# A change to a kernel

A Trainium2 kernel in raw Bass. Each change is traced through the code before it is run; then its result is given, and at the end why.

## The inputs

From the reference program:

~~~python
D_MODEL = 1024
BATCH = 1
SEQ = 256
DEPTH = 2
N_EVEN = (DEPTH + 1) // 2
N_ODD = DEPTH // 2
MEM_LEN = 256
NORM_EPS = 1e-6
MLA_HEADS = 8
MLA_NOPE = 64
MLA_ROPE = 32
MLA_QK = MLA_NOPE + MLA_ROPE
MLA_V = 64
MLA_Q_RANK = 384
MLA_KV_RANK = 256
ROPE_BASE = 10000.0
Q_BLOCK = 128
RW_HEADS = 8
RW_HEAD = 64
RW_DIM = RW_HEADS * RW_HEAD
RW_DECAY_LORA = 64
RW_AAA_LORA = 64
RW_GATE_LORA = 128
RW_LN_EPS = 64e-5
MLA_IN = MLA_Q_RANK + MLA_KV_RANK + MLA_ROPE
RW_IN = 3 * RW_DIM + RW_DECAY_LORA + RW_AAA_LORA + RW_GATE_LORA
EVEN_IN = MLA_IN + RW_IN
EVEN_MIX = MLA_HEADS * MLA_V + RW_DIM
SSM_INNER = 2 * D_MODEL
SSM_HEAD = 64
SSM_HEADS = SSM_INNER // SSM_HEAD
SSM_GROUPS = 4
SSM_STATE = 128
SSM_CONV = 4
SSM_CHUNK = 256
SSM_CONV_DIM = SSM_INNER + 2 * SSM_GROUPS * SSM_STATE
ODD_IN = SSM_INNER + SSM_CONV_DIM + SSM_HEADS
X_HEADS = 4
X_HEAD = 128
X_DIM = X_HEADS * X_HEAD
FFN_HIDDEN = -((-8 * D_MODEL) // (3 * 256)) * 256
EPS = 1e-6
CONV_WIDTH = 4
LRU_BLOCKS = 8
def setup_inputs(seed=0):
    out = dict(first_inputs(seed))
    for name, value in second_inputs(seed + 1).items():
        if name != "x":
            out[name + "_2"] = value
    return out
def setup_inputs(seed=0):
    import zlib
    import numpy as np
    out = dict(_drawn_inputs(seed))
    spreads = {}
    factors = {'mla_q_norm': 3.19,
     'mla_q_hnorm': 3.383,
     'mla_k_hnorm': 4.449,
     'xa_norm_x': 3.919,
     'xa_norm_mem': 2.769,
     'xa_q_hnorm': 3.499,
     'xa_k_hnorm': 3.944,
     'ln_mix_2': 2.69,
     'ln_ffn_2': 2.677,
     'e_lru_b_a_2': 8.0,
     'e_lru_b_i_2': 4.09,
     'e_q_norm_2': 8.0,
     'e_k_norm_2': 8.0,
     'e_sinks_2': 24.368,
     'o_out_norm_2': 21.594}
    for name, (base, spread) in spreads.items():
        noise = np.random.default_rng([zlib.crc32(name.encode()), seed]).standard_normal(out[name].shape)
        drawn = base * np.exp(spread * noise) if base else spread * noise
        out[name] = jnp.asarray(drawn.astype(out[name].dtype))
    for name, factor in factors.items():
        out[name] = (out[name] * factor).astype(out[name].dtype)
    return out
~~~

## The kernel

This version passes the check below. Parts that the changes do not touch are left out, as marked.

~~~python
from contextlib import ExitStack
import numpy as np
import concourse.bass as bass
from concourse import mybir
F32 = mybir.dt.float32
F32R = mybir.dt.float32r
I32 = mybir.dt.int32
U32 = mybir.dt.uint32
ALU = mybir.AluOpType
ACT = mybir.ActivationFunctionType
AX = mybir.AxisListType.X
P = 128
T = 256
TT = T // P
D = 1024
KD = D // P
# ... lines 17 to 28 left out
def shape_constants():
# ... lines 30 to 56 left out
    at, where = 0, {}
    for name, a in parts.items():
        where[name] = (at, a.shape[1])
# ... lines 60 to 65 stand in the diff
    def enter(self, stage):
        self.sem, self.count = self.new_semaphore(f"{stage}_{self.engine}_done"), 0
    def tick(self):
        self.count += 1
        return self.sem, 1
    def at(self):
        return self.sem, self.count
class Bank:
    def __init__(self, ap):
        self.ap, self.free = ap, None
class Slot:
    def __init__(self, ap, low, sem):
        self.ap, self.low, self.sem, self.loads, self.free, self.lent = ap, low, sem, 0, None, False
def build(nc, a, out, stages=None):
    with ExitStack() as ctx:
        def new_semaphore(name):
            return ctx.enter_context(nc.semaphore(name))
        def sb(name, cols, dt=F32):
            return ctx.enter_context(nc.sbuf_tensor(name, [P, cols], dt))
        consts = sb("consts", CONSTANTS.shape[1])
        h_sb = sb("h", TT * D)
        xT_base = nc.sbuf_base
        xT_sb = sb("xT", KD * T)
        memT_sb = sb("memT", KD * T)
# ... lines 90 to 99 stand in the diff
        h = h_sb[:].rearrange("p (t d) -> p t d", t=TT)
        xT = xT_sb[:].rearrange("p (k t) -> p k t", t=T)
# ... lines 102 to 104 left out
        x_parts = (x_high, x_low)
        PIECES, PIECE = 6, 1024
# ... lines 107 to 126 left out
        def room(cols, dt=F32):
# ... lines 128 to 144 left out
        V, S, M, G = (Lane(new_semaphore, n) for n in ("vector", "scalar", "tensor", "gpsimd"))
        block = ctx.enter_context(nc.Block())
# ... lines 147 to 154 left out
        def enter(stage, keep=0):
# ... lines 156 to 159 left out
            def _(dve):
                for due in unseen(dve, before):
                    dve.wait_ge(*due)
            @block.scalar
            def _(act):
                for due in unseen(act, before):
                    act.wait_ge(*due)
            @block.tensor
            def _(pe):
                for due in unseen(pe, before):
                    pe.wait_ge(*due)
            @block.gpsimd
            def _(pool):
                for due in unseen(pool, before):
# ... lines 174 to 189 stand in the diff
                    @block.sync
                    def _(sp):
                        sp.dma_start(dst, src, allow_slow_non_contiguous=True).then_inc(self.sem, 16)
                    return dst
                @block.gpsimd
                def _(pool):
# ... lines 196 to 204 stand in the diff
            while slots[slot_turn[0] % SLOTS].lent:
# ... lines 206 to 208 left out
        def load_weights(src, shape3):
            slot = take_slot()
            n = shape3[1] * shape3[2]
            view = slot.ap[0:shape3[0], 0:n].rearrange("p (k n) -> p k n", n=shape3[2])
            low = slot.low[0:shape3[0], 0:n].rearrange("p (k n) -> p k n", n=shape3[2])
            @block.sync
            def _(sp):
                for due in unseen(sp, slot.free):
                    sp.wait_ge(*due)
                sp.dma_start(view, src.rearrange("(k p) n -> p k n", p=shape3[0])).then_inc(slot.sem, 16)
            slot.loads += 1
            return slot, view, low, (slot.sem, 16 * slot.loads)
        def transpose_tiles(src, n_k, ready, dst, gain=None, gain_ready=None):
# ... lines 222 to 295 left out
            def _(pool):
                for due in unseen(pool, ready):
                    pool.wait_ge(*due)
                pool.tensor_tensor(x, x, const("minus_half")[:, 0:n], ALU.pow).then_inc(*G.tick())
            return G.at()
        def row_rstd(src, n, ready, eps=EPS):
# ... lines 302 to 313 left out
            def _(dve):
                dve.wait_ge(*summed)
                dve.tensor_scalar(rstd, rstd, 1.0 / n, eps, ALU.mult, ALU.add).then_inc(*V.tick())
            return rstd, reciprocal_root(rstd, TT, V.at())
        def norm_rows(src, n, ready, eps=EPS):
            rstd, have = row_rstd(src, n, ready, eps)
            scaled = room3(TT, n)
# ... lines 321 to 326 left out
            return scaled, V.at()
        def norm_turned(src, n, ready, dst, gain, gain_ready):
            scaled, have = norm_rows(src, n, ready)
# ... lines 330 to 340 stand in the diff
                    def _(pe):
                        for due in unseen(pe, bank.free, ready, landed):
# ... lines 343 to 350 left out
        def split_piece(view, low_view, shape, landed, after=None):
            at = piece_turn[0] % PIECES
            piece_turn[0] += 1
            n_p, n_k, n = shape
            high = piece_ring[0:n_p, at * PIECE:at * PIECE + n_k * n].rearrange("p (k n) -> p k n", n=n)
            @block.scalar
            def _(act):
                for due in unseen(act, landed, piece_free[at], after):
                    act.wait_ge(*due)
                act.copy(high, view).then_inc(*S.tick())
# ... lines 361 to 364 left out
                    def _(dve):
                        dve.wait_ge(*rounded)
                        dve.tensor_tensor(low_view, view, high.bitcast(F32), ALU.subtract).then_inc(*V.tick())
                    return V.at()
                @block.gpsimd
                def _(pool):
                    pool.wait_ge(*rounded)
                    pool.tensor_tensor(low_view, view, high.bitcast(F32), ALU.subtract).then_inc(*G.tick())
# ... lines 373 to 379 left out
        def project_parts(lhs, n_k, w, n_cols, ready, take, first_col=0, after=None, during={}):
            rows = P
# ... lines 382 to 434 left out
            def _(act):
                act.wait_ge(*have)
                act.copy(turned_sb[0:n, :], bank.ap[0:n, 0:T]).then_inc(*S.tick())
# ... lines 438 to 449 left out
            def _(dve):
                dve.wait_ge(*have)
                dve.tensor_copy(dst, bank2.ap[:, 0:TT * n].rearrange("p (t n) -> p t n", t=TT)).then_inc(*V.tick())
# ... lines 453 to 460 left out
                    def _(act):
                        act.wait_ge(*mark)
                        act.copy(dst[:, t, c0:c0 + n], ps).then_inc(*S.tick())
                    return S.at()
                @block.vector
                def _(dve):
                    dve.wait_ge(*mark)
                    dve.tensor_copy(dst[:, t, c0:c0 + n], ps).then_inc(*V.tick())
# ... lines 469 to 472 left out
            def _(dve):
                dve.wait_ge(*mark)
                dve.tensor_tensor(h[:, t, c0:c0 + n], h[:, t, c0:c0 + n], ps, ALU.add).then_inc(*V.tick())
# ... lines 476 to 514 left out
        def attention(q, k, v, heads, d, dv, scale, y, ready, mask=None, causal=False, sink=None):
# ... lines 516 to 709 left out
        def mla_and_rwkv():
            QR, KVR, RO, NO, HD = 384, 256, 32, 64, 96
            H = 8
# ... lines 713 to 734 stand in the diff
            cqT = room(3 * T).rearrange("p (k t) -> p k t", t=T)
            ckvT = room(2 * T).rearrange("p (k t) -> p k t", t=T)
            q = room3(TT, H * HD)
            kv = room3(TT, H * 128)
# ... lines 739 to 742 left out
# ... lines 743 to 749 stand in the diff
# ... lines 750 to 761 left out
                dve.tensor_scalar(tables[0], ang, np.pi / 2, None, ALU.add).then_inc(*V.tick())
                dve.wait_ge(*V.at())
                dve.tensor_scalar(turns, tables[0], np.pi, -TWO_PI, ALU.is_gt, ALU.mult).then_inc(*V.tick())
# ... lines 765 to 771 left out
            def _(act):
                act.wait_ge(*reduced)
                for x in tables:
                    act.activation(x, x, ACT.Sin).then_inc(*S.tick())
            rope_ready = S.at()
            before_norms = top[0]
# ... lines 778 to 791 stand in the diff
# ... lines 792 to 813 left out
            rwkv(proj[:, :, MI:IN], y[:, :, RW:2 * RW], keep, loaded)
            y_have = both()
            turned = transpose_split(y, KD, y_have, *x_parts, None, None)
# ... lines 817 to 823 stand in the diff
            def _(sp):
                for due in unseen(sp, have, slot.free):
                    sp.wait_ge(*due)
# ... lines 827 to 832 left out
            rows = {n: par.rows(a[n][0], RW) for n in names}
            r_k = par.rows(a["rw_r_k"][0].rearrange("h n -> (h n)"), RW)
            return (par, rows, r_k, w2a2, g2, dead_rows), mu, slot
        def rwkv_shift(p, have, par, mu, mu_slot):
            slot = take_slot()
# ... lines 838 to 842 left out
            def _(dve):
                for due in unseen(dve, slot.free):
                    dve.wait_ge(*due)
                dve.memset(prev[0:1, 0, :], 0.0).then_inc(*V.tick())
# ... lines 847 to 869 left out
        def rwkv(p, y, keep, loaded):
            RW, H, N = 512, 8, 64
# ... lines 872 to 928 left out
            def _(act):
                act.wait_ge(*have)
                act.activation(decay, decay, ACT.Sigmoid).then_inc(*S.tick())
                act.activation(lr, lr, ACT.Sigmoid).then_inc(*S.tick())
# ... lines 933 to 956 left out
            def _(dve):
                dve.wait_ge(*root)
                dve.tensor_tensor(by_head(kk), by_head(kk), norm.unsqueeze(2).to_broadcast([P, TT * H, N]),
                                  ALU.mult).then_inc(*V.tick())
# ... lines 961 to 984 left out
            def _(act):
                act.wait_ge(*excl)
                act.activation(scratch, scratch, ACT.Exp).then_inc(*S.tick())
# ... lines 988 to 1001 left out
            def _(act):
                act.wait_ge(*have)
                act.activation(carry[0:N, :], bank.ap[0:N, 0:H], ACT.Exp).then_inc(*S.tick())
# ... lines 1005 to 1119 left out
                    def _(act):
                        act.wait_ge(*have)
                        act.copy(w["rhs"], bank.ap[:, 0:256]).then_inc(*S.tick())
# ... lines 1123 to 1136 left out
                    def _(act):
                        act.wait_ge(*have)
                        act.copy(w["sa"], bank.ap[:, 0:256]).then_inc(*S.tick())
# ... lines 1140 to 1164 left out
                    def _(act):
                        act.wait_ge(*have)
                        act.copy(y[:, t, hv], bank.ap[:, 0:256]).then_inc(*S.tick())
# ... lines 1168 to 1275 left out
        def conv_project(w, first_col, n_tiles, taps, bias, params_ready, ready, func, finish, turned_by=project_turned):
# ... lines 1277 to 1321 left out
            def _(act):
                act.wait_ge(*have)
                act.activation(e, e, ACT.Exp, scale=-1.0).then_inc(*S.tick())
            have = S.at()
            @block.vector
            def _(dve):
                dve.wait_ge(*have)
                dve.tensor_scalar(w, e, 1.0, None, ALU.add).then_inc(*V.tick())
            have = V.at()
            @block.scalar
            def _(act):
                act.wait_ge(*have)
                act.activation(lw, w, ACT.Ln).then_inc(*S.tick())
# ... lines 1335 to 1351 left out
            return V.at()
# ... lines 1353 to 1373 stand in the diff
            x_at = top[0] - TT * INNER
# ... lines 1375 to 1377 left out
            def finish(i, squash, done, free, keep_mark):
# ... lines 1379 to 1383 left out
                def turn():
# ... lines 1385 to 1394 left out
                    def _(act):
                        act.wait_ge(*turned)
                        act.copy(x[:, :, i * P:(i + 1) * P], bank.ap[:, 0:T].rearrange("p (t n) -> p t n", t=TT)).then_inc(*S.tick())
                    bank.free = S.at()
# ... lines 1399 to 1405 stand in the diff
            wide = lambda r: r.unsqueeze(1).to_broadcast([P, TT, NH])
            made = {}
            def step_sizes():
                @block.vector
                def _(dve):
                    for due in unseen(dve, dt_have):
                        dve.wait_ge(*due)
                    dve.tensor_tensor(dt, dt, wide(dtb), ALU.add).then_inc(*V.tick())
                @block.scalar
                def _(act):
                    act.activation(alog, alog, ACT.Exp).then_inc(*S.tick())
# ... lines 1417 to 1436 left out
            xh = lambda ap, t: ap[:, t, :].rearrange("p (h n) -> p h n", n=HDM)
# ... lines 1438 to 1443 left out
            scaled = G.at()
# ... lines 1445 to 1469 left out
                def _(act):
                    act.wait_ge(*have)
                    act.copy(cb[g], bank.ap[:, 0:384]).then_inc(*S.tick())
# ... lines 1473 to 1503 left out
                def _(act):
                    act.wait_ge(*have)
                    act.activation(seg[b], seg[b], ACT.Exp).then_inc(*S.tick())
# ... lines 1507 to 1564 left out
            def _(dve):
                dve.wait_ge(*summed)
                dve.tensor_scalar(r, r, 1.0 / 512, EPS, ALU.mult, ALU.add).then_inc(*V.tick())
            root = reciprocal_root(r, TT * GR, V.at())
            @block.vector
            def _(dve):
                dve.wait_ge(*root)
                dve.tensor_tensor(y8, y8, r.unsqueeze(2).to_broadcast([P, TT * GR, 512]), ALU.mult).then_inc(*V.tick())
# ... lines 1573 to 1577 left out
        def cumulate(x, n, ready):
# ... lines 1579 to 1590 left out
            def _(dve):
                dve.wait_ge(*have)
                dve.tensor_copy(cum, bank.ap[:, 0:2 * n].rearrange("p (t n) -> p t n", t=TT)).then_inc(*V.tick())
# ... lines 1594 to 1606 left out
            def _(dve):
                dve.wait_ge(*have)
                dve.tensor_copy(cumT[0:n, :], bank.ap[0:n, 0:T]).then_inc(*V.tick())
            bank.free = V.at()
# ... lines 1611 to 1622 stand in the diff
            y = room3(TT, H * N)
            yT = room(4 * T).rearrange("p (k t) -> p k t", t=T)
# ... lines 1625 to 1638 stand in the diff
            parts = {}
            for t in range(TT):
                kt = kv[:, t, 0:H * N].rearrange("p (h n) -> p h n", n=N)
# ... lines 1642 to 1646 left out
            turned = transpose_tiles(y, 4, have, yT)
# ... lines 1648 to 1654 stand in the diff
            def _(dve):
                dve.wait_ge(*have)
                for t in range(TT):
# ... lines 1658 to 1666 stand in the diff
            hh, hl = ([split_room(f"{stage}_hidden{j}_{part}", T) for j in range(4)] for part in ("high", "low"))
# ... lines 1668 to 1674 stand in the diff
            down_landed = [new_semaphore(f"{stage}_down{b}_landed") for b in range(2)]
            up_done, silu_done, product_done, hh_done, hl_done, down_done = (
                new_semaphore(f"{stage}_{n}_done") for n in ("up", "silu", "product", "hidden_high", "hidden_low", "down"))
            up_high, up_low, down_high, down_low = (
                new_semaphore(f"{stage}_{n}_done") for n in ("up_high", "up_low", "down_high", "down_low"))
# ... lines 1680 to 1816 left out
        def experts_by_tile():
            E, FE, C = 8, 3584, 512
# ... lines 1819 to 1830 stand in the diff
            n_tiles_cell = room(4, I32)
# ... lines 1832 to 1834 left out
            rows = room3(TT, D)
# ... lines 1836 to 1838 left out
            def _(dve):
# ... lines 1840 to 1846 stand in the diff
                dve.wait_ge(*par_row.landed())
                dve.tensor_tensor(rows, rows, g_row.unsqueeze(1).to_broadcast([P, TT, D]), ALU.mult).then_inc(*V.tick())
# ... lines 1849 to 1854 left out
            def _(pe):
                for due in unseen(pe, bank.free):
                    pe.wait_ge(*due)
                pe.wait_ge(*normed)
# ... lines 1859 to 1878 left out
            def _(act):
                act.wait_ge(*have)
                act.activation(w2, w2, ACT.Exp).then_inc(*S.tick())
# ... lines 1882 to 1984 left out
            SLOTS_HERE = 7
# ... lines 1986 to 2195 left out
                dve.memset(hid[:, 0:1], 0.0).then_inc(*V.tick())
# ... lines 2197 to 2215 stand in the diff
            def _(dve):
                dve.memset(blocks_a, 0.0).then_inc(*V.tick())
                dve.memset(blocks_i, 0.0).then_inc(*V.tick())
            zeroed = V.at()
# ... lines 2220 to 2226 stand in the diff
                    par_blocks.load(dst[r, :, r], src.rearrange("(i two) p q -> two p i q", two=2)[half])
# ... lines 2228 to 2234 stand in the diff
            x = room3(NT4, T)
            gate = room3(NT4, T)
# ... lines 2237 to 2243 stand in the diff
            scratch = room(HK * N).rearrange("p (n m) -> p n m", m=N)
            halves = [room(HK * 32).rearrange("p (n m) -> p n m", m=32) for _ in range(2)]
            view = [qkv[:, t, :].rearrange("p (n m) -> p n m", m=N) for t in range(TT)]
            for t in range(TT):
# ... lines 2248 to 2250 left out
                            for n in ("rope_cos", "rope_sin"))
# ... lines 2252 to 2258 stand in the diff
                def _(act):
                    act.wait_ge(*mark)
                    act.activation(gate[:, i, :], ps, ACT.Gelu_apprx_tanh).then_inc(*S.tick())
# ... lines 2262 to 2265 left out
            for i in range(NT4):
                bank = take_bank()
                @block.tensor
                def _(pe):
                    for due in unseen(pe, bank.free, x_ready, qkv_have):
                        pe.wait_ge(*due)
                    pe.wait_ge(*par_blocks.landed())
# ... lines 2273 to 2313 left out
            def _(act):
                act.wait_ge(*have)
                act.activation(root, root, ACT.Sqrt).then_inc(*S.tick())
            have = S.at()
            @block.vector
            def _(dve):
# ... lines 2320 to 2327 left out
                dve.tensor_tensor(yT[:, 0:NT4, :], x, gate, ALU.mult).then_inc(*V.tick())
            lru_ready = V.at()
            have = attention(lambda t, i: view[t][:, i, :], lambda t, i: view[t][:, H + i // (H // KVH), :],
                             lambda t, i: view[t][:, HK + i // (H // KVH), :], H, N, N, N ** -0.5,
                             lambda i: y[:, :, i * N:(i + 1) * N], rotated, mask=const("band"), causal=True, sink=sinks)
            turned = transpose_tiles(y, 4, have, yT[:, NT4:KD, :])
# ... lines 2334 to 2348 stand in the diff
            small = {n: room3(TT, H) for n in ("log_decay", "beta", "cum", "grow", "to_end")}
# ... lines 2350 to 2356 stand in the diff
                def turn():
# ... lines 2358 to 2367 left out
                    def _(act):
                        act.wait_ge(*turned)
                        act.copy(qkv[:, :, i * P:(i + 1) * P], bank.ap[:, 0:T].rearrange("p (t n) -> p t n", t=TT)).then_inc(*S.tick())
                    bank.free = S.at()
# ... lines 2372 to 2378 stand in the diff
            ld, beta, cum, grow, to_end = (small[n] for n in ("log_decay", "beta", "cum", "grow", "to_end"))
            wide = lambda r: r.unsqueeze(1).to_broadcast([P, TT, H])
            made = {}
            def log_decays():
                @block.vector
                def _(dve):
                    for due in unseen(dve, small_have):
                        dve.wait_ge(*due)
                    dve.tensor_tensor(ld, gab[:, :, W:W + H], wide(dtb), ALU.add).then_inc(*V.tick())
                have = softplus(ld, soft, V.at())
                @block.scalar
                def _(act):
                    for due in unseen(act, small_have):
                        act.wait_ge(*due)
                    act.activation(alog, alog, ACT.Exp).then_inc(*S.tick())
# ... lines 2394 to 2406 left out
                def _(act):
                    act.wait_ge(*mark)
                    act.activation(gab[:, t, c0:c0 + n], ps, ACT.Silu).then_inc(*S.tick())
# ... lines 2410 to 2494 left out
            for t in range(TT):
# ... lines 2496 to 2523 left out
                    def _(act):
                        act.wait_ge(*have)
                        act.activation(w["DT"], w["DT"], ACT.Exp).then_inc(*S.tick())
# ... lines 2527 to 2574 left out
                for g, w in enumerate(groups):
# ... lines 2576 to 2647 left out
                    if t:
                        have = S.at()
                        @block.vector
                        def _(dve):
# ... lines 2652 to 2655 left out
                            dve.tensor_tensor(y[:, t, cols], y[:, t, cols], w["rhs"], ALU.add).then_inc(*V.tick())
# ... lines 2657 to 2669 left out
            y_have = V.at()
# ... lines 2671 to 2698 stand in the diff
            def src(which, c):
# ... lines 2700 to 2703 left out
        def dense_src(which, c):
            if which == "down":
                return a["e_ffn_w_down_2"][0][bass.ds(c, 256), :]
            return a[f"e_ffn_w_{which}_2"][0][:, bass.ds(c, 256)]
# ... lines 2708 to 2734 stand in the diff
        def _(sp):
            for due in unseen(sp, last):
                sp.wait_ge(*due)
            sp.dma_start(out[0].rearrange("(t p) d -> p t d", p=P), h).then_inc(stored, 16)
            sp.wait_ge(stored, 16)
def kernel(**inputs):
    from concourse import bacc
# ... lines 2742 to 2748 stand in the diff
    out = nc.dram_tensor("out", (1, T, D), F32, kind="ExternalOutput").ap()
# ... lines 2750 to 2752 left out
~~~

## The check

Each version is built for the chip and then run in the instruction-level simulator with its race detector on. The run must end, and the outputs must be finite and agree with the reference within bounds. A version can fail by a data race, a semaphore race, a deadlock, NaN or inf, wrong values, a read of memory that it has not written, or a refusal by the build. The simulator fills memory that was never written with NaN and refuses most reads of bytes that still belong to an earlier tile. The race detector takes semaphore waits and drains, with what follows from them, as order. Queue order serves between TensorE's matmuls and transposes, except in the row-tile case below; on another engine it does not order a compute instruction's write after an earlier compute instruction's read, whatever the distance. It also counts as data races, when nothing orders them, two engines on one PSUM bank and 32-partition quadrant, reads included; two matmuls from different row tiles of one tiling mode into one bank and quadrant; and two Pool instructions in which different Q7 cores both read or both write the same 16 partitions, the cores being counted from each operand's start partition. A wait on an engine's compute instruction covers its earlier compute instructions. Most reads of SBUF or PSUM bytes last written under another tensor's name are refused, padding included.

## Change 1, to the kernel above

~~~diff
--- before.py
+++ after.py
@@ -60,6 +60,32 @@
         at += a.shape[1]
     return np.concatenate([np.asarray(a, np.float32) for a in parts.values()], 1), where
 CONSTANTS, CONST_AT = shape_constants()
+COLUMN_PARAMS = [
+    ("ev_norm", 0, 1024), ("mla_q_norm", 0, 384), ("mla_kv_norm", 0, 256), ("xa_norm_x", 0, 1024), ("xa_norm_mem", 0, 1024),
+    ("ffn_norm", 0, 1024), ("od_norm", 0, 1024), ("ssm_conv_w", 0, 4 * 3072), ("ssm_conv_b", 0, 3072), ("ssm_gnorm", 0, 2048),
+    ("xa_norm_x", 1, 1024), ("xa_norm_mem", 1, 1024), ("ffn_norm", 1, 1024), ("ln_mix_2", 0, 1024), ("ln_mix_2", 1, 1024),
+    ("ln_ffn_2", 0, 1024), ("ln_ffn_2", 1, 1024), ("e_lru_conv_w_2", 0, 4 * 512), ("e_lru_conv_b_2", 0, 512),
+    ("e_lru_b_a_2", 0, 512), ("e_lru_b_i_2", 0, 512), ("e_lru_lambda_2", 0, 512), ("o_conv_w_2", 0, 4 * 3072),
+]
+ROW_PARAMS = [
+    ("mla_q_hnorm", 0, 96), ("mla_k_hnorm", 0, 96), ("xa_q_hnorm", 0, 128), ("xa_k_hnorm", 0, 128), ("xa_q_hnorm", 1, 128),
+    ("xa_k_hnorm", 1, 128), ("ssm_dt_bias", 0, 32), ("ssm_a_log", 0, 32), ("ssm_d", 0, 32), ("e_q_norm_2", 0, 64),
+    ("e_k_norm_2", 0, 64), ("e_sinks_2", 0, 8), ("o_a_log_2", 0, 8), ("o_dt_bias_2", 0, 8), ("o_out_norm_2", 0, 128),
+]
+def places(table, each):
+    at, where = 0, {}
+    for name, layer, n in table:
+        where[name, layer] = (at, n // each)
+        at += n // each
+    return where, at
+COLUMN_AT, COLUMNS = places(COLUMN_PARAMS, P)
+ROUTER_AT, COLUMNS = COLUMNS, COLUMNS + KD * 8
+ROW_AT, ROWS = places(ROW_PARAMS, 1)
+def laid_out_params(inputs):
+    cols = [np.asarray(inputs[name][layer]).reshape(-1, P).T for name, layer, _ in COLUMN_PARAMS]
+    cols.append(np.asarray(inputs["o_router_2"][0]).reshape(KD, P, 8).transpose(1, 0, 2).reshape(P, KD * 8))
+    rows = [np.asarray(inputs[name][layer]).reshape(1, -1) for name, layer, _ in ROW_PARAMS]
+    return np.concatenate(cols, 1), np.concatenate(rows, 1)
 class Lane:
     def __init__(self, new_semaphore, engine):
         self.new_semaphore, self.engine, self.sem, self.count = new_semaphore, engine, None, 0
@@ -90,10 +116,16 @@
         ring_base = nc.sbuf_base
         ring = sb("ring", SLOTS * SLOT)
         ring_low = nc.alloc_sbuf_tensor_at("ring_low", [P, SLOTS * SLOT], F32R, offset=ring_base)
-        SMALL = 1560
+        SMALL = COLUMNS + ROWS + TT
         small = sb("small_tensors", SMALL)
-        small_top = [0]
-        ARENA = 27040 - SMALL
+        params_landed = new_semaphore("params_landed"), 3 * 16
+        def column_param(name, layer=0):
+            at, n = COLUMN_AT[name, layer]
+            return small[:, at:at + n]
+        def row_param(name, layer=0):
+            at, n = ROW_AT[name, layer]
+            return small[:, COLUMNS + at:COLUMNS + at + n]
+        ARENA = (27040 - SMALL) // 8 * 8
         arena_base = nc.sbuf_base
         arena = sb("arena", ARENA)
         psum = ctx.enter_context(nc.psum_tensor("banks", [P, BANKS * BANK], F32))
@@ -174,16 +206,8 @@
                     pool.wait_ge(*due)
             top[0] = keep
         class Params:
-            def __init__(self, stage, local=False, by_sync=None):
-                self.sem, self.loads, self.local = new_semaphore(f"{stage}_params_landed"), 0, local
-                self.by_sync = not local if by_sync is None else by_sync
-            def space(self, cols, dt=F32):
-                if self.local:
-                    return room(cols, dt)
-                ap = small[:, small_top[0]:small_top[0] + cols]
-                small_top[0] += cols
-                assert small_top[0] <= SMALL, small_top[0]
-                return ap if dt == F32 else ap.bitcast(dt)
+            def __init__(self, stage, by_sync=False):
+                self.sem, self.loads, self.by_sync = new_semaphore(f"{stage}_params_landed"), 0, by_sync
             def load(self, dst, src):
                 self.loads += 1
                 if self.by_sync:
@@ -196,9 +220,7 @@
                     pool.dma_start(dst, src, allow_slow_non_contiguous=True).then_inc(self.sem, 16)
                 return dst
             def rows(self, src, n):
-                return self.load(self.space(n), src.partition_broadcast(P))
-            def cols(self, src, n):
-                return self.load(self.space(n // P), src.rearrange("(k p) -> p k", p=P))
+                return self.load(room(n), src.partition_broadcast(P))
             def landed(self):
                 return self.sem, 16 * self.loads
         def take_slot():
@@ -330,11 +352,15 @@
             if not isinstance(dst, tuple):
                 return transpose_tiles(scaled, n // P, have, dst, gain, gain_ready)
             return transpose_split(scaled, n // P, have, *dst, gain, gain_ready)
-        def project(lhs, n_k, w, n_cols, ready, take, first_col=0, rows=P):
+        def project(lhs, n_k, w, n_cols, ready, take, first_col=0, rows=P, loaded=None):
             chunk = 512 if n_k <= 8 else 256
             for c0 in range(0, n_cols, chunk):
                 n = min(chunk, n_cols - c0)
-                slot, view, _, landed = load_weights(w[:, first_col + c0:first_col + c0 + n], (rows, n_k, n))
+                if loaded is None:
+                    slot, view, _, landed = load_weights(w[:, first_col + c0:first_col + c0 + n], (rows, n_k, n))
+                else:
+                    slot, view, _, landed = loaded
+                    view = view[:, :, c0:c0 + n]
                 for t in range(TT):
                     bank = take_bank()
                     @block.tensor
@@ -713,22 +739,30 @@
             RW = 512
             MI = QR + KVR + RO
             IN = MI + 3 * RW + 256
-            par = Params("mix0")
-            g_in = par.cols(a["ev_norm"][0], D)
-            g_q = par.cols(a["mla_q_norm"][0], QR)
-            g_kv = par.cols(a["mla_kv_norm"][0], KVR)
-            gh_q = par.rows(a["mla_q_hnorm"][0], HD)
-            gh_k = par.rows(a["mla_k_hnorm"][0], HD)
-            pos = par.load(par.space(TT, I32), a["positions"][0].rearrange("(t p) -> p t", p=P))
-            yield
+            g_in, g_q, g_kv = (column_param(n) for n in ("ev_norm", "mla_q_norm", "mla_kv_norm"))
+            gh_q, gh_k = row_param("mla_q_hnorm"), row_param("mla_k_hnorm")
+            pos = small[:, COLUMNS + ROWS:SMALL].bitcast(I32)
             enter("mix0")
             proj = room3(TT, IN)
             y = room3(TT, D)
             keep = top[0]
-            normed = norm_turned(h, D, None, x_parts, g_in, par.landed())
+            normed = norm_turned(h, D, None, x_parts, g_in, params_landed)
             project_parts(x_parts, KD, a["ev_w_in"][0], IN, normed, copy_out(proj))
             have = both()
-            load_the_rest()
+            uq = load_weights(a["mla_w_uq"][0], (P, 3, H * HD))
+            ukv = load_weights(a["mla_w_ukv"][0], (P, 2, H * 128))
+            @block.vector
+            def _(dve):
+                dve.wait_ge(rest_sem, 16)
+            @block.scalar
+            def _(act):
+                act.wait_ge(rest_sem, 16)
+            @block.tensor
+            def _(pe):
+                pe.wait_ge(rest_sem, 16)
+            @block.gpsimd
+            def _(pool):
+                pool.wait_ge(rest_sem, 16)
             top[0] = 14200
             memory_once()
             top[0] = keep
@@ -743,7 +777,7 @@
             posf = room(TT)
             @block.vector
             def _(dve):
-                dve.wait_ge(*par.landed())
+                dve.wait_ge(*params_landed)
                 for due in unseen(dve, have):
                     dve.wait_ge(*due)
                 dve.tensor_copy(posf, pos).then_inc(*V.tick())
@@ -778,14 +812,14 @@
             loaded, mu, mu_slot = rwkv_load(have)
             write_shift = rwkv_shift(proj[:, :, MI:IN], have, loaded[0], mu, mu_slot)
             top[0] = before_norms
-            n1 = norm_turned(proj[:, :, 0:QR], QR, have, cqT, g_q, par.landed())
-            project(cqT, 3, a["mla_w_uq"][0], H * HD, n1, copy_out(q))
+            n1 = norm_turned(proj[:, :, 0:QR], QR, have, cqT, g_q, params_landed)
+            project(cqT, 3, a["mla_w_uq"][0], H * HD, n1, copy_out(q), loaded=uq)
             q_have = both()
             scratch = room(TT * H * HD).rearrange("p (n m) -> p n m", m=HD)
             flat = lambda x: x.rearrange("p t (h n) -> p (t h) n", n=HD)
-            n2 = norm_turned(proj[:, :, QR:QR + KVR], KVR, have, ckvT, g_kv, par.landed())
+            n2 = norm_turned(proj[:, :, QR:QR + KVR], KVR, have, ckvT, g_kv, params_landed)
             done_q = head_norm(flat(q), TT * H, HD, q_have, gh_q, scratch)
-            project(ckvT, 2, a["mla_w_ukv"][0], H * 128, n2, copy_out(kv))
+            project(ckvT, 2, a["mla_w_ukv"][0], H * 128, n2, copy_out(kv), loaded=ukv)
             kv_have = both()
             write_shift()
             kvh = [kv[:, t, :].rearrange("p (h n) -> p h n", h=H) for t in range(TT)]
@@ -817,7 +851,7 @@
             project_parts(x_parts, KD, a["ev_w_out"][0], D, turned, add_to_h, after=y_have)
         def rwkv_load(have):
             RW = 512
-            par = Params("rwkv", local=True, by_sync=True)
+            par = Params("rwkv", by_sync=True)
             slot = take_slot()
             slot.lent = True
             @block.sync
@@ -1353,21 +1387,13 @@
         def mamba():
             INNER, NH, HDM, GR, NS = 2048, 32, 64, 4, 128
             CONV = INNER + 2 * GR * NS
-            par = Params("mamba")
-            g_in = par.cols(a["od_norm"][0], D)
-            taps = par.space(24 * 4).rearrange("p (i j) -> p i j", j=4)
-            for j in range(4):
-                par.load(taps[:, :, j], a["ssm_conv_w"][0][j].rearrange("(i p) -> p i", p=P))
-            bias = par.cols(a["ssm_conv_b"][0], CONV)
-            dtb = par.rows(a["ssm_dt_bias"][0], NH)
-            alog = par.rows(a["ssm_a_log"][0], NH)
-            dsk = par.rows(a["ssm_d"][0], NH)
-            g_out = par.cols(a["ssm_gnorm"][0], INNER)
-            yield
+            g_in, bias, g_out = (column_param(n) for n in ("od_norm", "ssm_conv_b", "ssm_gnorm"))
+            taps = column_param("ssm_conv_w").rearrange("p (j i) -> p i j", j=4)
+            dtb, alog, dsk = (row_param(n) for n in ("ssm_dt_bias", "ssm_a_log", "ssm_d"))
             enter("mamba")
             dt = room3(TT, NH)
             top[0] = keep = -(-top[0] // 8) * 8
-            normed = norm_turned(h, D, None, x_parts, g_in, par.landed())
+            normed = norm_turned(h, D, None, x_parts, g_in, params_landed)
             top[0] = keep
             have_x = normed
             x = room3(TT, INNER)
@@ -1399,7 +1425,7 @@
                     keep_mark(turned)
                 after_take.append(turn)
             dt_have = project_few(a["od_w_in"][0], INNER + CONV, NH, normed, dt)
-            conv_project(a["od_w_in"][0], INNER, 24, taps, bias, par.landed(), normed, ACT.Silu, finish,
+            conv_project(a["od_w_in"][0], INNER, 24, taps, bias, params_landed, normed, ACT.Silu, finish,
                          project_turned_parts)
             soft = [room3(TT, NH) for _ in range(3)]
             dA = room3(TT, NH)
@@ -1611,12 +1637,8 @@
             return {"ap": cumT, "ready": V.at()}, {"ap": cum, "ready": copied}
         def cross(layer):
             H, N = 4, 128
-            par = Params(f"cross{layer}")
-            g_x = par.cols(a["xa_norm_x"][layer], D)
-            g_m = par.cols(a["xa_norm_mem"][layer], D)
-            gq = par.rows(a["xa_q_hnorm"][layer], N)
-            gk = par.rows(a["xa_k_hnorm"][layer], N)
-            yield
+            g_x, g_m = column_param("xa_norm_x", layer), column_param("xa_norm_mem", layer)
+            gq, gk = row_param("xa_q_hnorm", layer), row_param("xa_k_hnorm", layer)
             enter(f"cross{layer}")
             q = room3(TT, H * N)
             kv = room3(TT, 2 * H * N)
@@ -1625,14 +1647,14 @@
             mT = room(KD * T).rearrange("p (k t) -> p k t", t=T)
             @block.vector
             def _(dve):
-                dve.wait_ge(*par.landed())
+                dve.wait_ge(*params_landed)
                 for k in range(KD):
                     dve.tensor_scalar(mT[:, k, :], memT[:, k, :], g_m[:, k:k + 1], None, ALU.mult).then_inc(*V.tick())
             m_have = V.at()
             scaled, scaled_ready = norm_rows(h, D, None)
             project(mT, KD, a["xa_wkv"][layer], 2 * H * N, m_have, copy_out(kv))
             kv_have = both()
-            normed = transpose_tiles(scaled, KD, scaled_ready, xT, g_x, par.landed())
+            normed = transpose_tiles(scaled, KD, scaled_ready, xT, g_x, params_landed)
             project(xT, KD, a["xa_wq"][layer], H * N, normed, copy_out(q))
             q_have = both()
             scratch = room(TT * H * N).rearrange("p (n m) -> p n m", m=N)
@@ -1648,7 +1670,7 @@
             project(yT, 4, a["xa_wo"][layer], D, turned, add_to_h)
         def memory_once():
             mem = room3(TT, D)
-            par = Params("mem", local=True)
+            par = Params("mem")
             par.load(mem, a["mem"][0].rearrange("(t p) d -> p t d", p=P))
             rstd, have = row_rstd(mem, D, par.landed())
             @block.vector
@@ -1658,9 +1680,7 @@
                     dve.tensor_scalar(mem[:, t, :], mem[:, t, :], rstd[:, t:t + 1], None, ALU.mult).then_inc(*V.tick())
             return transpose_tiles(mem, KD, V.at(), memT)
         def swiglu(stage, gain, src, n_pairs):
-            par = Params(stage)
-            g = par.cols(gain, D)
-            yield
+            g = column_param(*gain)
             enter(stage)
             sg = [room(T) for _ in range(4)]
             hid = [room(T) for _ in range(4)]
@@ -1668,7 +1688,7 @@
             xh, xl = (split_room(f"{stage}_x_{part}", KD * T).rearrange("p (k t) -> p k t", t=T)
                       for part in ("high", "low"))
             scaled, scaled_ready = norm_rows(h, D, None)
-            normed = transpose_split(scaled, KD, scaled_ready, xh, xl, g, par.landed())
+            normed = transpose_split(scaled, KD, scaled_ready, xh, xl, g, params_landed)
             high = [split_room(f"{stage}_weights{b}_high", UNIT) for b in range(2)]
             steps = 2 * n_pairs
             up_landed = [new_semaphore(f"{stage}_up{b}_landed") for b in range(2)]
@@ -1819,12 +1839,10 @@
             NC = FE // C
             MAX_TILES = TT * 2 + E - 1
             TILES = MAX_TILES + 1
-            par = Params("moe")
-            g_col = par.cols(a["ln_ffn_2"][1], D)
-            rt = par.load(par.space(KD * E).rearrange("p (k n) -> p k n", n=E), a["o_router_2"][0].rearrange("(k p) n -> p k n", p=P))
-            yield
+            g_col = column_param("ln_ffn_2", 1)
+            rt = small[:, ROUTER_AT:ROUTER_AT + KD * E].rearrange("p (k n) -> p k n", n=E)
             enter("route")
-            par_row = Params("moe_row", local=True)
+            par_row = Params("moe_row")
             g_row = par_row.rows(a["ln_ffn_2"][1], D)
             slot_of, gate_of = room3(TT, TILES), room3(TT, TILES)
             expert_row = room(TILES, I32)
@@ -1840,7 +1858,7 @@
                 dve.wait_ge(*have)
                 for t in range(TT):
                     dve.tensor_scalar(rows[:, t, :], h[:, t, :], rstd[:, t:t + 1], None, ALU.mult).then_inc(*V.tick())
-            normed = transpose_tiles(rows, KD, V.at(), xT, g_col, par.landed())
+            normed = transpose_tiles(rows, KD, V.at(), xT, g_col, params_landed)
             @block.vector
             def _(dve):
                 dve.wait_ge(*normed)
@@ -2197,19 +2215,10 @@
         def lru_and_window():
             LW, H, KVH, N = 512, 8, 2, 64
             NT4 = LW // P
-            par = Params("mix2")
-            g_in = par.cols(a["ln_mix_2"][0], D)
-            taps = par.space(NT4 * 4).rearrange("p (i j) -> p i j", j=4)
-            for j in range(4):
-                par.load(taps[:, :, j], a["e_lru_conv_w_2"][0][j].rearrange("(i p) -> p i", p=P))
-            bias = par.cols(a["e_lru_conv_b_2"][0], LW)
-            b_a = par.cols(a["e_lru_b_a_2"][0], LW)
-            b_i = par.cols(a["e_lru_b_i_2"][0], LW)
-            lam = par.cols(a["e_lru_lambda_2"][0], LW)
-            gq = par.rows(a["e_q_norm_2"][0], N)
-            gk = par.rows(a["e_k_norm_2"][0], N)
-            sinks = par.rows(a["e_sinks_2"][0], H)
-            yield
+            g_in = column_param("ln_mix_2", 0)
+            taps = column_param("e_lru_conv_w_2").rearrange("p (j i) -> p i j", j=4)
+            bias, b_a, b_i, lam = (column_param(n) for n in ("e_lru_conv_b_2", "e_lru_b_a_2", "e_lru_b_i_2", "e_lru_lambda_2"))
+            gq, gk, sinks = (row_param(n) for n in ("e_q_norm_2", "e_k_norm_2", "e_sinks_2"))
             enter("mix2")
             blocks_a, blocks_i = room3(NT4, P), room3(NT4, P)
             @block.vector
@@ -2220,7 +2229,7 @@
             @block.gpsimd
             def _(pool):
                 pool.wait_ge(*zeroed)
-            par_blocks = Params("mix2_blocks", local=True)
+            par_blocks = Params("mix2_blocks")
             for dst, src in ((blocks_a, a["e_lru_w_a_2"][0]), (blocks_i, a["e_lru_w_i_2"][0])):
                 for half in range(2):
                     r = slice(half * N, (half + 1) * N)
@@ -2228,7 +2237,7 @@
             soft = [room(NT4) for _ in range(3)]
             @block.vector
             def _(dve):
-                dve.wait_ge(*par.landed())
+                dve.wait_ge(*params_landed)
                 dve.tensor_scalar(lam, lam, -1.0, None, ALU.mult).then_inc(*V.tick())
             lam_ready = softplus(lam, soft, V.at())
             yT = room3(KD, T)
@@ -2237,7 +2246,7 @@
             qkv = room3(TT, (H + 2 * KVH) * N)
             y = room3(TT, H * N)
             keep = top[0]
-            normed = norm_turned(h, D, None, xT, g_in, par.landed())
+            normed = norm_turned(h, D, None, xT, g_in, params_landed)
             project(xT, KD, a["e_w_in_2"][0], (H + 2 * KVH) * N, normed, copy_out(qkv), first_col=2 * LW)
             qkv_have = both()
             HK = H + KVH
@@ -2252,7 +2261,7 @@
                 rotated = rotate(view[t][:, 0:HK, 0:32], view[t][:, 0:HK, 32:64], cos, sin, None, done, halves)
             def finish(i, squash, done, free, keep_mark):
                 squash(x[:, i, :], normed)
-            conv_project(a["e_w_in_2"][0], 0, NT4, taps, bias, par.landed(), normed, ACT.Identity, finish)
+            conv_project(a["e_w_in_2"][0], 0, NT4, taps, bias, params_landed, normed, ACT.Identity, finish)
             x_ready = S.at()
             def take(i, ps, mark):
                 @block.scalar
@@ -2334,15 +2343,9 @@
             project(yT, KD, a["e_w_out_2"][0], D, [turned, lru_ready], add_to_h)
         def deltanet():
             H, N, W = 8, 128, 1024
-            par = Params("gdn")
-            g_in = par.cols(a["ln_mix_2"][1], D)
-            taps = par.space(24 * 4).rearrange("p (i j) -> p i j", j=4)
-            for j in range(4):
-                par.load(taps[:, :, j], a["o_conv_w_2"][0][j].rearrange("(i p) -> p i", p=P))
-            alog = par.rows(a["o_a_log_2"][0], H)
-            dtb = par.rows(a["o_dt_bias_2"][0], H)
-            g_out = par.rows(a["o_out_norm_2"][0], N)
-            yield
+            g_in = column_param("ln_mix_2", 1)
+            taps = column_param("o_conv_w_2").rearrange("p (j i) -> p i j", j=4)
+            alog, dtb, g_out = (row_param(n) for n in ("o_a_log_2", "o_dt_bias_2", "o_out_norm_2"))
             enter("gdn")
             qkv = room3(TT, 3 * W)
             gab = room3(TT, W + 2 * H)
@@ -2350,7 +2353,7 @@
             soft = [room3(TT, H) for _ in range(3)]
             cumT, betaT = room(T), room(T)
             keep = top[0]
-            normed = norm_turned(h, D, None, x_parts, g_in, par.landed())
+            normed = norm_turned(h, D, None, x_parts, g_in, params_landed)
             top[0] = keep
             def finish(i, squash, done, free, keep_mark):
                 ready = squash(done, [free, normed])
@@ -2372,7 +2375,7 @@
                     keep_mark(turned)
                 after_take.append(turn)
             small_have = project_few(a["o_w_in_2"][0], 4 * W, 2 * H, normed, gab[:, :, W:])
-            conv_project(a["o_w_in_2"][0], 0, 24, taps, None, par.landed(), normed, ACT.Silu, finish,
+            conv_project(a["o_w_in_2"][0], 0, 24, taps, None, params_landed, normed, ACT.Silu, finish,
                          project_turned_parts)
             conv_done, conv_used = S.at(), [M.at(), V.at()]
             qk = qkv[:, :, 0:2 * W]
@@ -2671,28 +2674,35 @@
             turned = transpose_split(y, KD, y_have, *x_parts, None, None)
             project_parts(x_parts, KD, a["o_w_out_2"][0], D, turned, add_to_h, after=y_have)
         enter("start")
-        const_sem = new_semaphore("constants_landed")
+        const_sem, rest_sem = new_semaphore("constants_landed"), new_semaphore("other_constants_landed")
         x_sem = new_semaphore("x_landed")
+        FIRST = CONST_AT["after_neg"][0]
         @block.sync
         def _(sp):
-            sp.dma_start(consts[:], a["constants"]).then_inc(const_sem, 16)
             sp.dma_start(h, a["x"][0].rearrange("(t p) d -> p t d", p=P)).then_inc(x_sem, 16)
+            sp.dma_start(consts[:, CONSTANTS.shape[1] - 16:], a["constants"][:, CONSTANTS.shape[1] - 16:]).then_inc(const_sem, 16)
+            sp.dma_start(consts[:, 0:FIRST], a["constants"][:, 0:FIRST]).then_inc(const_sem, 16)
+        @block.scalar
+        def _(act):
+            act.dma_start(small[:, 0:COLUMNS], a["column_params"]).then_inc(params_landed[0], 16)
+            act.dma_start(small[:, COLUMNS:COLUMNS + ROWS], a["row_params"][0].partition_broadcast(P)).then_inc(params_landed[0], 16)
+            act.dma_start(small[:, COLUMNS + ROWS:SMALL].bitcast(I32), a["positions"][0].rearrange("(t p) -> p t", p=P),
+                          allow_slow_non_contiguous=True).then_inc(params_landed[0], 16)
+            act.dma_start(consts[:, FIRST:CONSTANTS.shape[1] - 16],
+                          a["constants"][:, FIRST:CONSTANTS.shape[1] - 16]).then_inc(rest_sem, 16)
         @block.vector
         def _(dve):
-            dve.wait_ge(const_sem, 16)
+            dve.wait_ge(const_sem, 32)
             dve.wait_ge(x_sem, 16)
         @block.scalar
         def _(act):
-            act.wait_ge(const_sem, 16)
             act.wait_ge(x_sem, 16)
         @block.tensor
         def _(pe):
-            pe.wait_ge(const_sem, 16)
-            pe.wait_ge(x_sem, 16)
+            pe.wait_ge(const_sem, 32)
         @block.gpsimd
         def _(pool):
-            pool.wait_ge(const_sem, 16)
-            pool.wait_ge(x_sem, 16)
+            pool.wait_ge(const_sem, 32)
         F = 2816
         def ffn_src(layer):
             w13, w2 = a["ffn_w13"][layer], a["ffn_w2"][layer]
@@ -2708,27 +2718,18 @@
         plan = {
             "mix0": mla_and_rwkv,
             "cross0": lambda: cross(0),
-            "ffn0": lambda: swiglu("ffn0", a["ffn_norm"][0], ffn_src(0), F // 256),
+            "ffn0": lambda: swiglu("ffn0", ("ffn_norm", 0), ffn_src(0), F // 256),
             "mamba": mamba,
             "cross1": lambda: cross(1),
-            "ffn1": lambda: swiglu("ffn1", a["ffn_norm"][1], ffn_src(1), F // 256),
+            "ffn1": lambda: swiglu("ffn1", ("ffn_norm", 1), ffn_src(1), F // 256),
             "mix2": lru_and_window,
-            "ffn2": lambda: swiglu("ffn2", a["ln_ffn_2"][0], dense_src, F // 256),
+            "ffn2": lambda: swiglu("ffn2", ("ln_ffn_2", 0), dense_src, F // 256),
             "gdn": deltanet,
             "moe": experts_by_tile,
         }
-        plan = {name: emit() for name, emit in plan.items() if stages is None or name in stages}
-        names = list(plan)
-        next(plan[names[0]])
-        def load_the_rest():
-            for name in names[1:]:
-                next(plan[name])
-        if names[0] != "mix0":
-            load_the_rest()
-            if "cross0" in names or "cross1" in names:
-                memory_once()
-        for name in names:
-            next(plan[name], None)
+        for name, emit in plan.items():
+            if stages is None or name in stages:
+                emit()
         stored = new_semaphore("output_stored")
         last = [lane.at() for lane in (V, S, M, G) if lane.count]
         @block.sync
@@ -2742,7 +2743,10 @@
     from concourse.bass_utils import run_bass_kernel_spmd
     nc = bacc.Bacc("TRN2", target_bir_lowering=False, num_devices=1)
     arrays, aps = {}, {}
-    for name, value in [*inputs.items(), ("constants", CONSTANTS)]:
+    columns, rows = laid_out_params(inputs)
+    packed = {name for name, *_ in COLUMN_PARAMS + ROW_PARAMS} | {"o_router_2"}
+    apart = {name: value for name, value in inputs.items() if name not in packed or name == "ln_ffn_2"}
+    for name, value in [*apart.items(), ("constants", CONSTANTS), ("column_params", columns), ("row_params", rows)]:
         value = np.ascontiguousarray(value)
         arrays[f"in_{name}"] = value
         aps[name] = nc.dram_tensor(f"in_{name}", value.shape, mybir.dt.from_np(value.dtype), kind="ExternalInput").ap()
~~~

### Trace

1. The hunks in order.
 - Host tables `COLUMN_PARAMS`, `ROW_PARAMS`, `places`, `laid_out_params`.
 - `small` becomes one packed tensor, `params_landed` is one semaphore with target 48, and `ARENA` is recomputed.
 - `Params` loses `space` and `cols`; `by_sync` now defaults to False.
 - `project` gains `loaded`.
 - `mix0`: parameters come from `small`, `uq` and `ukv` are loaded early, and four engines wait on `rest_sem`.
 - `rwkv_load`, `mamba`, `cross`, `memory_once`, `swiglu`, `experts_by_tile`, `lru_and_window`, `deltanet`: parameter views and waits change.
 - Start: split constant loads, parameter loads on the scalar queue, fewer waits.
 - The plan loses its generators; the host feeds new inputs.

2. Column count. The first ten entries give 8+3+2+8+8+8+8+96+24+16 = 181. Seven entries of 8 bring 237. Then 16+4+4+4+4+96 = 128 makes 365. The router adds 8*8 = 64, so `ROUTER_AT` = 365 and `COLUMNS` = 429. Rows: 192+512+96+128+8+8+8+128 = 1080. `SMALL` = 429+1080+2 = 1511.

3. Space. `ARENA` = (27040-1511)//8*8 = 25528, larger than the old 25480, so no stage loses room. `small` takes 6044 bytes, 6048 if padded to 32, and the arena takes 102112 bytes. The padded sum is 108160, exactly the old 27040*4. Does `arena_base = nc.sbuf_base`, taken after `small`, still name the arena's first byte? It does if a tensor's size is padded when it is allocated, or if nothing is aligned. It would not if only the next start were aligned. The printed code does not show this, and it remains a small residual doubt.

4. Values. A column vector v becomes `reshape(-1, P).T`, so element [p, k] is v[k*128+p], equal to the removed "(k p) -> p k". For `ssm_conv_w` the flat row index is j*24+i, and the view `"p (j i) -> p i j"` with j=4 puts tap j of tile i at column 24j+i. First: (0,0) is column 0. Middle: i=5, j=2 is column 53. Last: i=23, j=3 is column 95. For `e_lru_conv_w_2` the stride is 4 and the last is column 15. The router `reshape(KD, P, 8).transpose(1, 0, 2)` gives [p, k, e] with row k*128+p, as "(k p) n -> p k n" did. Values agree.

5. Who writes `small`? Three DMAs cover columns 0 to 428, 429 to 1508, and 1509 to 1510. Each adds 16 to `params_landed`, and every shown wait uses 48. The Trainium skill's DMA page warns that two DMAs in flight on one semaphore can satisfy an intermediate value early; 48 is the full total, so all three have landed. `pos` is a same-width bitcast of bytes written through `small`. No column is unwritten.

6. Readers of row parameters without their own wait. In `mamba` the scalar engine runs `act.activation(alog, alog, ACT.Exp)` with no printed parameter wait there. All parameters had landed before vector work of `mix0`, where `dve.wait_ge(*params_landed)` is printed, and `enter` makes each later stage's engines wait on earlier lanes. `gh_q` is read after the vector wait at `posf`. The in-place changes of `alog` and `lam` touch distinct columns, used by one stage each.

7. Start semaphores. `const_sem` gets two increments of 16 and waiters ask 32, the full sum. `x_sem` and `rest_sem` get one each. Vector and scalar wait on x; tensor and Pool do not. Does either read `h` directly? `norm_rows` returns `V.at()` for `scaled`, the tensor engine transposes `scaled` after that mark, and Pool's root works on `rstd` after `V.at()`. Scalar lacks a constant wait; its first work before `rest_sem` is squaring or copying data, and marks it takes from tensor or vector carry the constant wait.

8. Which constants are read before `rest_sem`? The first norm reads `minus_half[:, 0:2]` on Pool, and transposes need an identity. The early loads cover `0:FIRST` and the last 16 columns, and the root of 16 heads needs 16 columns of `minus_half`, matching a final block of width 16. The layout itself stands in left-out lines. After `project_parts` all four compute engines wait `rest_sem` at 16 before `memory_once`, the rope work and the masks. The middle range is written by one DMA, so later reads are ordered.

9. Early weights. `uq` is (128, 3, 768) = 2304 columns and `ukv` is (128, 2, 1024) = 2048. `project` already loads 8*512 = 4096 columns, so both fit a slot. In `project` with `loaded=uq`: c0=0 reads columns 0:512; c0=512 unpacks `loaded` afresh and reads 512:768. For `ukv` the trips are 0:512 and 512:1024. The view is not sliced twice. The landed mark is the slot's own semaphore at its count, still unchanged if the slot is not reused.

10. Can the ring wrap before use? Between the two loads and their reads, `rwkv_load` takes one slot and marks it `lent`, and `rwkv_shift` takes another. That is s, s+1, s+2, s+3. `memory_once` loads through `Params`, not a slot. With four or more slots nothing overwrites `uq`; with three, the shift's slot would be `uq`'s. `SLOTS` is in left-out lines. Six pieces and 4096-column slots beside a 27040-column budget leave room for four, but this is not proved. The `uq` and `ukv` slots are not marked lent, so this is the riskiest access.

11. Does anything block? The sync queue issues `uq` and `ukv` after waiting `slot.free`, set by the tensor reads of `project_parts`, which depend on no later sync instruction. `rwkv_load` comes later on the queue. The scalar queue issues its four DMAs before its x wait, and none of them waits. No cycle forms.

12. Removed methods. `Params("mem")`, `"moe_row"` and `"mix2_blocks"` had `local=True`, hence the Pool queue; the new default is also the Pool queue. The Pool wait on `zeroed` still precedes the block loads. `rwkv` keeps the sync queue, and `rows` still uses `room`. `ln_ffn_2` stays an input for `g_row`. With `stages=None`, `mix0` is first and calls `memory_once`, so `memT` is written before `cross`. All yields go together with the plan's `next` calls.

13. Weighing. Packing, counts and waits close on printed lines. The open points are the four-slot ring distance, the constant layout around `FIRST`, and the base after a 6044-byte tensor; none shows a failure. The riskiest access is the late matmul read of `uq`, closed by its own `landed` mark provided four slots exist. The forecast is that the version passes.

Verdict before the run: it passes the check (chance of passing: 77 in 100).

### Result

The version was refused by the build.

~~~text
AssertionError: SBUF tensor x_low_51 offset=221084 not aligned to 32
  line 2754, in kernel: build(nc, aps, out)
  line 136, in build: x_low = in_three(nc.alloc_sbuf_tensor_at("x_low", [P, KD * T], F32R, offset=arena_base + 4 * (ARENA - KD * T)))
~~~

## Trying a fix

Step 3 left this open. Line 136's `x_low` offset, 221084, less 4 * (25528 - 2048) = 93920 leaves `arena_base` = 127164, 28 past a 32-byte multiple, as 6044 is. `SMALL` = 1511 set that off. The allocation needs 1512 columns; `SMALL` must stay, as it bounds the two-column `pos`.

~~~diff
--- before.py
+++ after.py
@@ -118,5 +118,5 @@
         ring_low = nc.alloc_sbuf_tensor_at("ring_low", [P, SLOTS * SLOT], F32R, offset=ring_base)
         SMALL = COLUMNS + ROWS + TT
-        small = sb("small_tensors", SMALL)
+        small = sb("small_tensors", -(-SMALL // 8) * 8)
         params_landed = new_semaphore("params_landed"), 3 * 16
         def column_param(name, layer=0):
~~~

The tensor now takes 6048 bytes, so `arena_base` becomes 127168 and the `x_low` offset 221088, both multiples of 32. The total is 1512 + 25528 = 27040 columns, the old budget. The added column is neither loaded nor read. The build stopped before the stages, so the unprinted slot count, the constant layout around `FIRST` and the reduced waits could still hide a second fault; they remain the main risk. Chance of passing: 77 in 100.

The patched version passed the check.

The run confirms that an allocation of 1512 columns cures the misaligned base; the patched version was not run on a chip. Waits and overlaps stay as they were, and the cost is one unused column. The cause says "`SMALL` must stay", which is false: `pos` and its DMA destination could end at `COLUMNS + ROWS + TT` with `SMALL` rounded. No other printed place needs mending.

## Why change 1 failed

The deciding rule comes from the message: an SBUF tensor placed by `alloc_sbuf_tensor_at` needs an offset that is a multiple of 32. `nc.sbuf_base`, read after `small`, adds no padding. Before the change `SMALL = 1560` protected these lines, being 6240 bytes = 195 * 32.

On a chip. The build refuses this version, so no program exists and nothing reaches a chip.

The trace in hindsight. Step 3 came close to the fault and let it go. It computed 6044 bytes and asked whether `arena_base` "still name[s] the arena's first byte", then left "a small residual doubt". It asked which byte the base names, not whether an explicit offset built on it stays aligned, and it tested only the padded total.

The printed lines gave the warning. The new `ARENA = (27040 - SMALL) // 8 * 8` rounds the arena's length to 32 bytes, while `SMALL` just above is left at 1511. Rounding the length does nothing for the start, and the remainder could be worked out before the build. Step 13 then listed the base among points of which "none shows a failure".

Step 8 is loose: before `rest_sem` the printed root is over `TT` = 2 columns, so the 16-head root does not explain the early 16-column load. The counts in steps 2 and 4 are right.

To carry over. When a change resizes the tensor that sits right before a saved `nc.sbuf_base`, take its bytes per partition modulo 32 and carry the remainder into every `alloc_sbuf_tensor_at` offset built on that base. Rounding the following region's length does not align its start.
